# A change to a kernel

A Trainium2 kernel in Tile for eight cores. Each change is traced through the code before it is run; then its result is given, and at the end why.

## The inputs

From the reference program:

~~~python
D_MODEL = 1024
BATCH = 1
SEQ = 1024
DEPTH = 1
M_HEADS = 4
M_QK_DIM = 128
M_V_DIM = 256
M_QK = M_HEADS * M_QK_DIM
M_WIDTH = M_HEADS * M_V_DIM
M_CHUNK = 64
CONV_WIDTH = 4
A_HEADS = 8
A_HEAD_DIM = 64
A_V_DIM = 2 * A_HEAD_DIM
A_QK = A_HEADS * 2 * A_HEAD_DIM
A_WIDTH = A_HEADS * A_V_DIM
Q_BLOCK = 128
ROPE_THETA = 500000.0
ROPE_DIMS = A_HEAD_DIM // 4
EPS = 1e-6
SPLIT_SIZES = (2 * M_QK, M_WIDTH, 4 * M_HEADS, M_WIDTH, M_WIDTH, A_QK, A_QK, A_WIDTH, A_WIDTH, 2 * D_MODEL)
IN_COLS = sum(SPLIT_SIZES)
kernel_name = "hybrid_mlstm_diffattn_gated_block"
_drawn_inputs = setup_float32
def setup_float32(seed: int = 0) -> dict:
    key = jax.random.key(0)
    ks = jax.random.split(key, 16)
    f32 = jnp.float32
    nrm = lambda k, shp, s: (jax.random.normal(k, shp, f32) * s)
    x = nrm(ks[0], (BATCH, SEQ, D_MODEL), 1.0)
    pre_norm_g = 1.0 + nrm(ks[1], (DEPTH, D_MODEL), 0.02)
    w_in = nrm(ks[2], (DEPTH, D_MODEL, IN_COLS), D_MODEL ** -0.5)
    conv_w = nrm(ks[3], (DEPTH, CONV_WIDTH, 2 * M_QK), CONV_WIDTH ** -0.5)
    conv_b = nrm(ks[4], (DEPTH, 2 * M_QK), 0.02)
    f_base = jnp.linspace(3.0, 6.0, M_HEADS, dtype=f32)
    zero = jnp.zeros((M_HEADS,), f32)
    gate_base = jnp.stack([zero, f_base, zero, f_base])[None]
    gate_b = gate_base + nrm(ks[5], (DEPTH, 4, M_HEADS), 0.1)
    m_norm_g = 1.0 + nrm(ks[6], (DEPTH, M_WIDTH), 0.02)
    lambda_qk = nrm(ks[7], (DEPTH, 4, A_HEAD_DIM), 0.1)
    a_norm_g = 1.0 + nrm(ks[8], (DEPTH, A_V_DIM), 0.02)
    w_branch_m = nrm(ks[9], (DEPTH, M_WIDTH, D_MODEL), M_WIDTH ** -0.5)
    w_branch_a = nrm(ks[10], (DEPTH, A_WIDTH, D_MODEL), A_WIDTH ** -0.5)
    b_merge = nrm(ks[11], (DEPTH, 2 * D_MODEL), 0.02)
    w_out = nrm(ks[12], (DEPTH, D_MODEL, D_MODEL), D_MODEL ** -0.5)
    post_norm_g = 1.0 + nrm(ks[13], (DEPTH, D_MODEL), 0.02)
    return {"x": x, "pre_norm_g": pre_norm_g, "w_in": w_in, "conv_w": conv_w, "conv_b": conv_b,
            "gate_b": gate_b, "m_norm_g": m_norm_g, "lambda_qk": lambda_qk, "a_norm_g": a_norm_g,
            "w_branch_m": w_branch_m, "w_branch_a": w_branch_a, "b_merge": b_merge, "w_out": w_out,
            "post_norm_g": post_norm_g}
def setup_float32(seed=0):
    import zlib
    import numpy as np
    out = dict(_drawn_inputs(seed))
    spreads = {}
    factors = {'conv_b': 7.969, 'm_norm_g': 7.125, 'a_norm_g': 4.69, 'b_merge': 8.0, 'post_norm_g': 3.88}
    for name, (base, spread) in spreads.items():
        noise = np.random.default_rng([zlib.crc32(name.encode()), seed]).standard_normal(out[name].shape)
        drawn = base * np.exp(spread * noise) if base else spread * noise
        out[name] = __import__('jax').numpy.asarray(drawn.astype(out[name].dtype))
    for name, factor in factors.items():
        out[name] = (out[name] * factor).astype(out[name].dtype)
    return out
def setup_inputs():
    return {k: jnp.asarray(v).astype(jnp.bfloat16) for k, v in setup_float32(0).items()}
~~~

## The kernel

This version passes the check below. Parts that the changes do not touch are left out, as marked.

~~~python
import numpy as np
import concourse.bass as bass
import concourse.tile as tile
from concourse import mybir
from concourse.masks import make_identity
from concourse.kernels.custom_comms.mesh import tile_mesh_alltoall_device
from concourse.replica_groups import get_cc_xor_peer_info
F32 = mybir.dt.float32
BF = mybir.dt.bfloat16
ALU = mybir.AluOpType
ACTF = mybir.ActivationFunctionType
AX = mybir.AxisListType
GROUPS = [list(range(8))]
EPS = 1e-6
LAM_INIT = 0.2
def input_shard_spec():
    return {}
def bc(ap, axis, n):
    u = ap.unsqueeze(axis)
    shape = list(u.shape)
    shape[axis] = n
    return u.to_broadcast(shape)
def rope_tables():
    inv = 500000.0 ** (-np.arange(0, 16, 2, dtype=np.float32) / 16.0)
    ang = np.arange(1024, dtype=np.float32)[:, None] * inv[None, :]
    cs = np.stack([np.cos(ang), np.sin(ang)], axis=1).astype(np.float32)
    return np.ascontiguousarray(cs.reshape(8, 128, 2, 8).transpose(1, 2, 0, 3))
def kernel(tc, ins, outs):
    nc = tc.nc
    V, S, G, T, SY = nc.vector, nc.scalar, nc.gpsimd, nc.tensor, nc.sync
    out = outs[0]
    pid = nc.partition_id()
    x, w_in = ins["x"], ins["w_in"]
    head = pid // 2
# ... lines 35 to 41 stand in the diff
        tc.psum_pool(name="ps", bufs=1) as pp,
    ):
        def mm(name="mm"):
            return pp.tile([128, 512], F32, name=name, tag="mm", bufs=2)
        def tpt():
            return pp.tile([128, 1024], BF, name="tp", tag="tp", bufs=1)
        xt = cp.tile([128, 8, 1024], BF, name="xt", tag="xt")
        xr = x[0].rearrange("(t p) d -> p t d", p=128)
        wTq = cp.tile([128, 8, 1, 128], BF, name="wTq", tag="wTq")
        wTg = cp.tile([128, 8, 2, 128], BF, name="wTg")
        wN = cp.tile([128, 8, 912], BF, name="wN", tag="wN")
        wN1, wN2 = wN[:, :, 0:400], wN[:, :, 400:912]
        def wcol(off, n=128):
            return w_in[0, :, bass.ds(off, n)].rearrange("(k p) c -> p k c", p=128)
        g8r = cp.tile([8, 128], BF, name="g8r")
        cw_b = cp.tile([128, 4], BF, name="cw_b")
        cb_r = cp.tile([1, 128], BF, name="cb_r")
        rope = cp.tile([128, 2, 8, 8], F32, name="rope")
        gb_b = cp.tile([128, 4], BF, name="gb_b")
        bm_b = cp.tile([128, 2], BF, name="bm_b")
        ng_b = cp.tile([128, 2], BF, name="ng_b")
        lqk_b = cp.tile([128, 4, 64], BF, name="lqk_b")
        xo = cp.tile([128, 1024], BF, name="xo")
        pg_b = cp.tile([128, 1024], BF, name="pg_b")
        SY.dma_start(out=xt[:, 0, :], in_=xr[:, 0, :])
        S.dma_start(out=xt[:, 1, :], in_=xr[:, 1, :])
        SY.dma_start(out=g8r[:], in_=ins["pre_norm_g"][0].rearrange("(k p) -> k p", p=128))
        SY.dma_start(out=xt[:, 2, :], in_=xr[:, 2, :])
        for b in range(3):
            SY.dma_start(out=wN1[:, :, b * 128:(b + 1) * 128], in_=wcol(4112 + 1024 * b + pid * 128))
        SY.dma_start(out=wN1[:, :, 384:400], in_=w_in[0, :, 2048:2064].rearrange("(k p) c -> p k c", p=128))
        SY.dma_start(out=xt[:, 3, :], in_=xr[:, 3, :])
        SY.dma_start(out=gb_b[:], in_=ins["gate_b"][0:1, :, bass.ds(head, 1)].rearrange("o g h -> o (g h)").to_broadcast([128, 4]))
        SY.dma_start(out=xt[:, 4:6, :], in_=xr[:, 4:6, :])
        SY.dma_start(out=xt[:, 6:8, :], in_=xr[:, 6:8, :])
        SY.dma_start(out=wTq[:, :, 0, :], in_=wcol(qkoff))
        SY.dma_start(out=cw_b[:], in_=ins["conv_w"][0, :, bass.ds(qkoff, 128)].rearrange("j c -> c j"))
        SY.dma_start(out=cb_r[:], in_=ins["conv_b"][0:1, bass.ds(qkoff, 128)])
        SY.dma_start(out=lqk_b[:], in_=ins["lambda_qk"][0:1].rearrange("o a b -> o (a b)").to_broadcast([128, 256]))
# ... lines 81 to 83 left out
        SY.dma_start(out=ng_b[:, 0:1], in_=ins["m_norm_g"][0:1, bass.ds(pid * 128, 128)].rearrange("o c -> c o"))
        SY.dma_start(out=ng_b[:, 1:2], in_=ins["a_norm_g"][0:1, :].rearrange("o c -> c o"))
        SY.dma_start(out=rope[:], in_=rope_dram[:])
# ... lines 87 to 91 left out
        SY.dma_start(out=w_ba[:], in_=ins["w_branch_a"][0].rearrange("(k p) c -> p k c", p=128))
        w_bm = cp.tile([128, 8, 1024], BF, name="w_bm")
        SY.dma_start(out=w_bm[:], in_=ins["w_branch_m"][0].rearrange("(k p) c -> p k c", p=128))
        SY.dma_start(out=xo[:], in_=x[0, bass.ds(pid * 128, 128), :])
        SY.dma_start(out=pg_b[:], in_=ins["post_norm_g"][0:1, :].to_broadcast([128, 1024]))
        ident = cp.tile([128, 128], BF, name="ident")
# ... lines 98 to 100 left out
        identf = cp.tile([128, 128], F32, name="identf")
        onesf = cp.tile([128, 128], F32, name="onesf")
# ... lines 103 to 105 left out
        tri = cp.tile([128, 2, 128], BF, name="tri")
# ... lines 107 to 111 left out
        def warmup(n):
            for _ in range(n):
                T.matmul(warm[:, 0:128], ident[:], ident[:], start=True, stop=True)
        gcol = cp.tile([128, 8], F32, name="gcol")
# ... lines 116 to 118 left out
        xnT = cp.tile([128, 8, 1024], BF, name="xnT", tag="xnT")
        def xsq(t):
            junk = wp.tile([128, 1024], BF, name="junk", tag="b2", bufs=3)
            if t == 0:
                V.scalar_tensor_tensor(junk[:], xt[:, t, :], 1.0 / 1024, xt[:, t, :], ALU.mult, ALU.mult,
                                       accum_out=ssq[:, t:t + 1])
            else:
                S.activation(junk[:], xt[:, t, :], ACTF.Square, scale=1.0 / 32, accum_out=ssq[:, t:t + 1])
        def xrs(t):
            G.tensor_scalar(var[:, t:t + 1], ssq[:, t:t + 1], EPS, None, ALU.add)
            G.tensor_tensor(rst[:, t:t + 1], var[:, t:t + 1], mhalf[:, 0:1], ALU.pow)
        def xdg(t):
            dg = wp.tile([128, 128], BF, name="dg", bufs=3)
            V.tensor_scalar(dg[:], ident[:], rst[:, t:t + 1], None, ALU.mult)
            return dg
        def xtrans(t, dg):
            tx = pp.tile([128, 8, 128], F32, name="tx", tag="S", bufs=2)
            for k in range(8):
                T.matmul(tx[:, k, :], xt[:, t, k * 128:(k + 1) * 128], dg[:], start=True, stop=True)
            return tx
        def xevac(t, tx):
            V.tensor_tensor(xnT[:, :, t * 128:(t + 1) * 128], tx[:], bc(gcol[:], 2, 128), ALU.mult)
        qk2 = cp.tile([128, 2, 1024], BF, name="qk2", tag="qk2")
        qpad = cp.tile([128, 1028], BF, name="qpad", tag="qpad")
        mine = cp.tile([128, 1024], BF, name="mine", tag="hx")
        theirs = cp.tile([128, 1024], BF, name="theirs", tag="hb")
        V.memset(qpad[:, 0:2], 0.0)
        V.memset(qpad[:, 1026:1028], 0.0)
        def proj_T(w, b, hf):
            ps = mm()
            for k in range(8):
                T.matmul(ps[:], w[:, k, b, :], xnT[:, k, hf * 512:(hf + 1) * 512], start=(k == 0), stop=(k == 7))
            return ps
        def qk_proj(hf):
            ps = proj_T(wTq, 0, hf)
            S.copy(qpad[:, 2 + hf * 512:2 + (hf + 1) * 512], ps[:])
        aqk = cp.tile([128, 8, 2, 128], BF, name="aqk", tag="aqk")
        av = cp.tile([128, 8, 129], BF, name="av")
        V.memset(av[:, :, 128:129], 1.0)
        gn = cp.tile([128, 8, 4], F32, name="gn")
        gb = cp.tile([128, 4], F32, name="gb")
        def natural(t):
            ps = mm()
            for k in range(8):
                T.matmul(ps[:, 0:400], xnT[:, k, t * 128:(t + 1) * 128], wN1[:, k, :], start=(k == 0), stop=(k == 7))
            return ps
        def nevac(t, ps):
            S.copy(aqk[:, t].rearrange("p b c -> p (b c)"), ps[:, 0:256])
# ... lines 167 to 326 stand in the diff
            qv = aqk[:, ts_].rearrange("p t b (c d) -> p t (b c) d", c=2)
            x1, x2 = qv[:, :, :, 0:8], qv[:, :, :, 8:16]
            r1 = wp.tile([128, 4, 4, 8], F32, name="r1")
            r2 = wp.tile([128, 4, 4, 8], F32, name="r2")
            r3 = wp.tile([128, 4, 4, 8], F32, name="r3")
            r4 = wp.tile([128, 4, 4, 8], F32, name="r4")
            V.tensor_tensor(r1[:], x1, cosb, ALU.mult)
            G.tensor_tensor(r2[:], x2, sinb, ALU.mult)
            V.tensor_tensor(r3[:], x2, cosb, ALU.mult)
# ... lines 336 to 341 stand in the diff
                    T.transpose(tp[:, t * 128:(t + 1) * 128], aqk[:, hf * 4 + t, i, :], ident[:])
                V.tensor_copy(qkT[:, i, hf * 512:(hf + 1) * 512], tp[:, 0:512])
        def conv(hf):
            ps = mm("cv")
            for j in range(4):
                T.matmul(ps[:], cdg[:, j, :], qpad[:, hf * 512 + j:hf * 512 + j + 512], start=(j == 0), stop=False)
            T.matmul(ps[:], cb_r[:], onesb[0:1, :], start=False, stop=True)
            th = wp.tile([128, 512], F32, name="th", tag="b2", bufs=3)
            S.activation(th[:], ps[:], ACTF.Tanh, scale=0.5)
            V.scalar_tensor_tensor(mine[:, hf * 512:(hf + 1) * 512], th[:], 1.0, ps[:], ALU.add, ALU.mult)
        mv = cp.tile([128, 8, 129], BF, name="mv")
        V.memset(mv[:, :, 128:129], 1.0)
        def mproj(g):
            ps = mm("mv")
            for t in range(4):
                for k in range(8):
# ... lines 358 to 425 stand in the diff
        def scan_step(step):
            pn = pp.tile([128, 2, 129], F32, name="pn", tag="tp", bufs=1)
            cs = (step, 7 - step)
            for d in range(2):
                c = cs[d]
                T.matmul(pn[:, d, 0:129], SD[:, d, c, :], mv[:, c, :], start=True, stop=(step == 0))
                if step > 0:
                    T.matmul(pn[:, d, 0:129], qw[:, d, c, :], Cb[:, d, c, :], start=False, stop=True)
            if step < 7:
                pc = mm("pc")
                for d in range(2):
                    c = cs[d]
                    T.matmul(pc[:, d * 129:d * 129 + 129], kw[:, d, c, :], mv[:, c, :], start=True, stop=True)
                for d in range(2):
                    c = cs[d]
                    cn = c + 1 if d == 0 else c - 1
                    if step == 0:
                        V.tensor_copy(Cb[:, d, cn, :], pc[:, d * 129:d * 129 + 129])
                    else:
                        V.scalar_tensor_tensor(Cb[:, d, cn, :], Cb[:, d, c, :], dec[:, d, c:c + 1],
                                               pc[:, d * 129:d * 129 + 129], ALU.mult, ALU.add)
# ... lines 447 to 450 left out
            V.tensor_tensor(dn[:], dn[:], guard[:, step, :], ALU.max)
            V.reciprocal(dn[:], dn[:])
            for d in range(2):
                c = cs[d]
                if step < 4:
                    S.activation(hm[:, c, :], pn[:, d, 0:128], ACTF.Copy, scale=dn[:, d:d + 1])
# ... lines 457 to 465 left out
        def scores(hf, k):
            Sp = pp.tile([128, 2, 512], F32, name="Sp", tag="S", bufs=2)
            for c in range(2):
                T.matmul(Sp[:, c, :], qkT[c * 64:(c + 1) * 64, 1, k * 128:(k + 1) * 128],
                         qkT[c * 64:(c + 1) * 64, 0, hf * 512:(hf + 1) * 512], start=True, stop=True)
            S.activation(PTs[hf][:, k].rearrange("p c s -> p (c s)"), Sp[:].rearrange("p c s -> p (c s)"),
                         ACTF.Exp, scale=0.125)
# ... lines 473 to 475 left out
        def onorm_a(t):
            V.tensor_scalar(orst[:, t:t + 1], ossq[:, t:t + 1], EPS, None, ALU.add)
            G.tensor_tensor(orst[:, t:t + 1], orst[:, t:t + 1], mhalf[:, 0:1], ALU.pow)
        def onorm_b(t):
            V.scalar_tensor_tensor(hb[:, t, :], oall[:, t, :], orst[:, t:t + 1], gzz[:, t, 1, :], ALU.mult, ALU.mult)
        def otrans(hf):
            tp = tpt()
            for t in range(4):
                T.transpose(tp[:, t * 128:(t + 1) * 128], hb[:, hf * 4 + t, :], ident[:])
            V.tensor_scalar(hbT[:, hf * 4:hf * 4 + 4, :].rearrange("p t s -> p (t s)"), tp[:, 0:512], ngc[:, 1:2], None, ALU.mult)
        def pv_mm(t):
            PT, q = PTs[t // 4], t % 4
            po = pp.tile([128, 2, 129], F32, name="po", tag="po" if t < 4 else "S", bufs=1 if t < 4 else 2)
            for c in range(2):
                for k in range(8):
                    T.matmul(po[:, c, :], PT[:, k, c, q * 128:(q + 1) * 128], av[:, k, :], start=(k == 0), stop=(k == 7))
            return po
        def pv_a(t, po):
            V.reciprocal(rall[:, t, :], po[:, :, 128])
            cf = wp.tile([128, 1], F32, name="cf")
            V.tensor_tensor(cf[:], rall[:, t, 1:2], neglam[:], ALU.mult)
            o0 = wp.tile([128, 128], F32, name="o0")
            S.activation(o0[:], po[:, 0, 0:128], ACTF.Copy, scale=rall[:, t, 0:1])
            return cf, o0
        def pv_b(t, po, cf, o0):
            V.scalar_tensor_tensor(oall[:, t, :], po[:, 1, 0:128], cf[:, 0:1], o0[:], ALU.mult, ALU.add)
            jk = wp.tile([128, 128], F32, name="jk")
            S.activation(jk[:], oall[:, t, :], ACTF.Square, scale=128 ** -0.5, accum_out=ossq[:, t:t + 1])
        def pv(t):
            po = pv_mm(t)
            cf, o0 = pv_a(t, po)
# ... lines 507 to 536 stand in the diff
        yT = cp.tile([128, 8, 128], BF, name="yT", tag="g8")
        okm = cp.tile([128, 16], F32, name="okm")
        okj = cp.tile([128, 16], F32, name="okj")
        okc = cp.tile([128, 1], F32, name="okc")
        oki = cp.tile([1, 1], mybir.dt.int32, name="oki")
        rflat = rall[:].rearrange("p t c -> p (t c)")
        def merge_gate(i, hf):
            ps = proj_T(wTg, i, hf)
            S.activation(gT[:, i, hf * 4:hf * 4 + 4, :].rearrange("p t s -> p (t s)"), ps[:], ACTF.Tanh,
                         scale=0.5, bias=bmh[:, i:i + 1])
        def branch(w, act, ps, ms):
            for m in ms:
                for k in range(8):
                    T.matmul(ps[:, m % 4 * 128:(m % 4 + 1) * 128], w[:, k, m * 128:(m + 1) * 128], act[:, k, :],
                             start=(k == 0), stop=(k == 7))
        def gated(i, hf, dst, ps):
            V.scalar_tensor_tensor(dst, gR[:, i, hf * 4:hf * 4 + 4, :].rearrange("p t s -> p (t s)"), 1.0, ps[:],
                                   ALU.add, ALU.mult)
        def yslice(tile_, hf):
# ... lines 556 to 564 stand in the diff
            V.tensor_scalar(mtot[:], mtot[:], EPS, None, ALU.add)
            G.tensor_tensor(mrst[:], mtot[:], mhalf[:, 0:4], ALU.pow)
            pv_b(4, po4, *c4)
            merge_gate(1, 0)
            po5 = pv_mm(5)
            for h in range(4):
                V.tensor_scalar(mdg[:, h, :], ident[:], mrst[:, h:h + 1], None, ALU.mult)
            pm = pp.tile([128, 4, 128], F32, name="pm", tag="po", bufs=1)
            T.matmul(pm[:], onesb[:, 0:128], mdg[:], start=True, stop=True)
# ... lines 574 to 576 left out
            for h in range(2):
                V.tensor_tensor(haN[:, h * 4:h * 4 + 4, :].rearrange("p (h b) s -> p h b s", b=2),
                                haRb[:, h * 4:h * 4 + 4, 0:128].rearrange("p (h b) s -> p h b s", b=2),
                                bc(pm[:, h * 2:h * 2 + 2, :], 2, 2), ALU.mult)
            onorm_b(4)
            merge_gate(1, 1)
# ... lines 583 to 585 left out
            tile_mesh_alltoall_device(tc, gR[:, 1], gT[:, 1], replica_groups=GROUPS, stream="g1")
# ... lines 587 to 606 left out
            with tc.If(okv < 2048):
                with tc.For_i(0, 8, 1) as t:
# ... lines 609 to 627 left out
                    tp = tpt()
# ... lines 629 to 631 left out
                    po = pp.tile([128, 2, 129], F32, name="pof", tag="po", bufs=1)
                    for k in range(8):
                        T.matmul(po[:, 0, 0:128], fb[:, 3, k * 128:(k + 1) * 128], av[:, k, 0:128], start=(k == 0), stop=(k == 7))
                    on = wp.tile([128, 128], F32, name="on", bufs=1)
# ... lines 636 to 674 left out
        with tc.collective(replica_groups=GROUPS, shared_outs=[every[:]], sems=2, stream="fin") as cc:
            for arm in tc.SwitchCoreId([mybir.EngineType.Pool, mybir.EngineType.SP], n=128):
                r = arm.logical % 8
                if r != 0:
                    peer = get_cc_xor_peer_info(arm.logical, r)
                    for n in range(2):
                        cc.remote_dma(every[:, n, r, :], yo[:, n, :], remote_sem=cc.sems[n], pid=peer.peer_pid,
                                      routing_id=peer.peer_routing_id, dma_engine_mask=peer.peer_dma_mask)
                else:
                    cc.wait_entry_barrier(synchronizes=[every[:]])
# ... lines 685 to 687 left out
                    for n in range(2):
                        cc.wait_inc(cc.sems[n], total, acquire=[every[:, n]])
                        SY.dma_start(out=outr[:, 1:8, n * 512:(n + 1) * 512], in_=every[:, n, 1:8])
~~~

## The check

Each version is built for the chip and then run in the instruction-level simulator with its race detector on. The run must end, and the outputs must be finite and agree with the reference within bounds. A version can fail by a data race, a semaphore race, a deadlock, NaN or inf, wrong values, a read of memory that it has not written, or a refusal by the build. The simulator fills memory that was never written with NaN and refuses most reads of bytes that still belong to an earlier tile. Tile gives a tile its slot at its first write; tiles of one tag take their slots in the order in which the code first writes them, while other ready work may be reordered; a deadlock over slots is found when the kernel is built.

## Change 1, to the kernel above

~~~diff
--- before.py
+++ after.py
@@ -35,7 +35,7 @@
     par = pid % 2
     qkoff = par * 512 + head * 128
     rope_dram = nc.inline_tensor(rope_tables(), name="rope_tab")
-    mw_dram = nc.dram_tensor("mw_rows", [2, 2, 8, 128], BF)
+    mw_dram = nc.dram_tensor("mw_rows", [2, 8, 128], BF)
     with (
         tc.sbuf_pool(name="const", bufs=1) as cp,
         tc.sbuf_pool(name="work", bufs=2) as wp,
@@ -167,160 +167,8 @@
             V.tensor_copy(av[:, t, 0:128], ps[:, 256:384])
             V.tensor_tensor(gn[:, t, :].unsqueeze(2), ps[:, 384:400].rearrange("p (g h) -> p g h", h=4)[:, :, bass.ds(head, 1)],
                             gb[:].unsqueeze(2), ALU.add)
-        with tc.manual_schedule(engines={mybir.EngineType.PE, mybir.EngineType.DVE, mybir.EngineType.Activation,
-                                         mybir.EngineType.Pool}):
-            warmup(30)
-            xsq(0)
-            xsq(1)
-            xrs(0)
-            tg = tpt()
-            T.transpose(tg[:, 0:8], g8r[:], ident[0:8, 0:8])
-            V.tensor_copy(gcol[:], tg[:, 0:8])
-            warmup(10)
-            tx0 = xtrans(0, xdg(0))
-            xrs(1)
-            xsq(2)
-            dg1 = xdg(1)
-            xevac(0, tx0)
-            warmup(10)
-            tx1 = xtrans(1, dg1)
-            xrs(2)
-            dg2 = xdg(2)
-            xevac(1, tx1)
-            tx2 = xtrans(2, dg2)
-            xevac(2, tx2)
-            warmup(30)
-            V.tensor_copy(gb[:], gb_b[:])
-            n0 = natural(0)
-            xsq(3)
-            n1 = natural(1)
-            nevac(0, n0)
-            xrs(3)
-            tx = xtrans(3, xdg(3))
-            pend = n1
-            for t in range(4, 9):
-                if t < 8:
-                    xsq(t)
-                    xrs(t)
-                xevac(t - 1, tx)
-                nt = natural(t - 2)
-                nevac(t - 3, pend)
-                pend = nt
-                if t < 8:
-                    tx = xtrans(t, xdg(t))
-            n7 = natural(7)
-            nevac(6, pend)
-            nevac(7, n7)
-            V.tensor_copy(identf[:], ident[:])
-            cw = cp.tile([128, 4], F32, name="cw")
-            V.tensor_copy(cw[:], cw_b[:])
-            cdg = cp.tile([128, 4, 128], BF, name="cdg", tag="cdg")
-            for j in range(4):
-                V.tensor_scalar(cdg[:, j, :], ident[:], cw[:, j:j + 1], None, ALU.mult)
-            lp = cp.tile([128, 2, 64], F32, name="lp")
-            V.tensor_tensor(lp[:], lqk_b[:, 0:4:2, :], lqk_b[:, 1:4:2, :], ALU.mult)
-            ls = cp.tile([128, 2], F32, name="ls")
-            V.tensor_reduce(ls[:], lp[:], axis=AX.X, op=ALU.add)
-            le = cp.tile([128, 2], F32, name="le")
-            S.activation(le[:], ls[:], ACTF.Exp)
-            neglam = cp.tile([128, 1], F32, name="neglam")
-            V.scalar_tensor_tensor(neglam[:], le[:, 1:2], -LAM_INIT, le[:, 0:1], ALU.add, ALU.subtract)
-            ngc = cp.tile([128, 2], F32, name="ngc")
-            V.tensor_scalar(ngc[:, 0:1], ng_b[:, 0:1], 0.25, None, ALU.mult)
-            V.tensor_scalar(ngc[:, 1:2], ng_b[:, 1:2], 0.5 * (1.0 - LAM_INIT), None, ALU.mult)
-            bmh = cp.tile([128, 2], F32, name="bmh")
-            V.tensor_scalar(bmh[:], bm_b[:], 0.5, None, ALU.mult)
-        fg = gn[:, :, 1:4:2]
-        ga_ = cp.tile([128, 8, 2], F32, name="ga_")
-        V.scalar_tensor_tensor(ga_[:], fg, -1.0, fg, ALU.mult, ALU.max)
-        S.activation(ga_[:], ga_[:], ACTF.Exp, scale=-1.0)
-        S.activation(ga_[:], ga_[:], ACTF.Ln, bias=1.0)
-        g4 = cp.tile([128, 4, 8], F32, name="g4")
-        V.scalar_tensor_tensor(g4[:, 0:2, :].rearrange("p d t -> p t d"), fg, 0.0, ga_[:], ALU.min, ALU.subtract)
-        V.tensor_copy(g4[:, 2:4, :].rearrange("p d t -> p t d"), gn[:, :, 0:4:2])
-        psq = pp.tile([128, 512], F32, name="psq", tag="po", bufs=1)
-        for q in range(4):
-            T.transpose(psq[0:8, q * 128:(q + 1) * 128], g4[:, q, :], identf[:])
-        g8 = cp.tile([8, 4, 128], F32, name="g8", tag="g8")
-        V.tensor_copy(g8[:], psq[0:8, :].rearrange("p (q s) -> p q s", q=4))
-        zz = cp.tile([8, 128], F32, name="zz")
-        V.memset(zz[:], 0.0)
-        F8 = cp.tile([8, 2, 128], F32, name="F8")
-        u8 = cp.tile([8, 2, 128], F32, name="u8")
-        cm8 = cp.tile([8, 2, 128], F32, name="cm8")
-        rev = slice(None, None, -1)
-        V.tensor_tensor_scan(F8[:, 0, :], g8[:, 0, :], zz[:], 0.0, ALU.add, ALU.add)
-        V.tensor_tensor_scan(F8[:, 1, rev], g8[:, 1, rev], zz[:], 0.0, ALU.add, ALU.add)
-        V.tensor_tensor(u8[:], g8[:, 2:4, :], F8[:], ALU.subtract)
-        V.tensor_tensor_scan(cm8[:, 0, :], u8[:, 0, :], zz[:], -3.0e38, ALU.max, ALU.add)
-        V.tensor_tensor_scan(cm8[:, 1, rev], u8[:, 1, rev], zz[:], -3.0e38, ALU.max, ALU.add)
-        ac = cp.tile([8, 4], F32, name="ac")
-        V.tensor_copy(ac[:, 0:1], F8[:, 0, 127:128])
-        V.tensor_copy(ac[:, 1:2], F8[:, 1, 0:1])
-        V.tensor_tensor(ac[:, 2:3], ac[:, 0:1], cm8[:, 0, 127:128], ALU.add)
-        V.tensor_tensor(ac[:, 3:4], ac[:, 1:2], cm8[:, 1, 0:1], ALU.add)
-        psr = pp.tile([128, 512], F32, name="psr", tag="po", bufs=1)
-        for q in range(4):
-            T.matmul(psr[0:1, q * 8:(q + 1) * 8], ac[:, q:q + 1], identf[0:8, 0:8], start=True, stop=True)
-        row = cp.tile([1, 4, 9], F32, name="row")
-        V.memset(row[:], 0.0)
-        V.tensor_copy(row[:, 0:2, 0:8], psr[0:1, 0:16].rearrange("p (d t) -> p d t", d=2))
-        gm = cp.tile([1, 16], F32, name="gm")
-        V.tensor_copy(gm[:], psr[0:1, 16:32])
-        V.tensor_tensor_scan(row[:, 2, 1:9], row[:, 0, 0:8], gm[:, 0:8], 0.0, ALU.add, ALU.max)
-        V.tensor_tensor_scan(row[:, 3, 7::-1], row[:, 1, 7::-1], gm[:, 15:7:-1], 0.0, ALU.add, ALU.max)
-        psb = pp.tile([128, 512], F32, name="psb", tag="po", bufs=1)
-        T.matmul(psb[:, 0:36], onesf[0:1, :], row[:].rearrange("p q t -> p (q t)"), start=True, stop=True)
-        T.matmul(psb[0:8, 64:65], row[:, 2, 0:8], onesf[0:1, 0:1], start=True, stop=True)
-        T.matmul(psb[0:8, 65:66], row[:, 3, 1:9], onesf[0:1, 0:1], start=True, stop=True)
-        bcst = cp.tile([128, 4, 9], F32, name="bcst")
-        V.tensor_copy(bcst[:], psb[:, 0:36].rearrange("p (q t) -> p q t", q=4))
-        ms8 = cp.tile([8, 2], F32, name="ms8")
-        V.tensor_copy(ms8[:], psb[0:8, 64:66])
-        A_bc = bcst[:, 0:2, 0:8]
-        mst = cp.tile([128, 2, 8], F32, name="mst")
-        men = cp.tile([128, 2, 8], F32, name="men")
-        V.tensor_copy(mst[:, 0, :], bcst[:, 2, 0:8])
-        V.tensor_copy(mst[:, 1, :], bcst[:, 3, 1:9])
-        V.tensor_copy(men[:, 0, :], bcst[:, 2, 1:9])
-        V.tensor_copy(men[:, 1, :], bcst[:, 3, 0:8])
-        M8 = cp.tile([8, 2, 128], BF, name="M8")
-        W8f = cp.tile([8, 2, 128], F32, name="W8f")
-        sc = 0.25 * 128 ** -0.5
-        for d in range(2):
-            V.tensor_scalar(M8[:, d, :], cm8[:, d, :], ms8[:, d:d + 1], -1.0, ALU.max, ALU.mult)
-            S.activation(W8f[:, d, :], M8[:, d, :], ACTF.Exp, bias=ms8[:, d:d + 1])
-        SY.dma_start(out=mw_dram[0].rearrange("d t s -> t d s"), in_=M8[:])
-        Mb = cp.tile([128, 2, 8, 128], BF, name="Mb", tag="wTq")
-        SY.dma_start(out=Mb[:].rearrange("p d t s -> p (d t s)"),
-                     in_=mw_dram[0].rearrange("d t s -> (d t s)").unsqueeze(0).to_broadcast([128, 2048]))
-        W8 = cp.tile([8, 2, 128], BF, name="W8")
-        V.tensor_scalar(W8[:], W8f[:], sc, None, ALU.mult)
-        SY.dma_start(out=mw_dram[1].rearrange("d t s -> t d s"), in_=W8[:])
-        Wb = cp.tile([128, 2, 8, 128], BF, name="Wb", tag="Wb")
-        SY.dma_start(out=Wb[:].rearrange("p d t s -> p (d t s)"),
-                     in_=mw_dram[1].rearrange("d t s -> (d t s)").unsqueeze(0).to_broadcast([128, 2048]))
-        FM8 = cp.tile([8, 2, 128], F32, name="FM8")
-        V.tensor_tensor(FM8[:], F8[:], M8[:], ALU.subtract)
-        psn = pp.tile([128, 512], F32, name="psn", tag="po", bufs=1)
-        for d in range(2):
-            T.transpose(psn[:, d * 8:(d + 1) * 8], u8[:, d, :], identf[0:8, 0:8])
-            T.transpose(psn[:, 16 + d * 8:24 + d * 8], FM8[:, d, :], identf[0:8, 0:8])
-        un = cp.tile([128, 2, 8], F32, name="un")
-        V.tensor_copy(un[:], psn[:, 0:16].rearrange("p (d t) -> p d t", d=2))
-        guard = cp.tile([128, 8, 2], F32, name="guard")
-        S.activation(guard[:, :, 0], psn[:, 16:24], ACTF.Exp, scale=-1.0)
-        S.activation(guard[:, ::-1, 1], psn[:, 24:32], ACTF.Exp, scale=-1.0)
-        am = cp.tile([128, 2, 8], F32, name="am")
-        V.tensor_tensor(am[:], A_bc, men[:], ALU.subtract)
-        kwt = cp.tile([128, 2, 8], F32, name="kwt")
-        V.tensor_tensor(kwt[:], am[:], un[:], ALU.add)
-        S.activation(kwt[:], kwt[:], ACTF.Exp)
-        dec = cp.tile([128, 2, 8], F32, name="dec")
-        V.tensor_tensor(dec[:], am[:], mst[:], ALU.add)
-        S.activation(dec[:], dec[:], ACTF.Exp)
         qkT = cp.tile([128, 2, 1024], BF, name="qkT", tag="qkT")
-        for hf in range(2):
+        def rope_rot(hf):
             ts_ = slice(hf * 4, hf * 4 + 4)
             cosb = bc(rope[:, 0, ts_, :], 2, 4)
             sinb = bc(rope[:, 1, ts_, :], 2, 4)
@@ -336,6 +184,7 @@
             G.tensor_tensor(r4[:], x1, sinb, ALU.mult)
             V.tensor_tensor(x1, r1[:], r2[:], ALU.subtract)
             V.tensor_tensor(x2, r3[:], r4[:], ALU.add)
+        def rope_T(hf):
             for i in range(2):
                 tp = tpt()
                 for t in range(4):
@@ -358,68 +207,42 @@
                     T.matmul(ps[:, t * 128:(t + 1) * 128], xnT[:, k, (g * 4 + t) * 128:(g * 4 + t + 1) * 128], wN2[:, k, 0:128],
                              start=(k == 0), stop=(k == 7))
             V.tensor_copy(mv[:, g * 4:g * 4 + 4, 0:128], ps[:].rearrange("p (t c) -> p t c", t=4))
-        qk_proj(0)
-        qk_proj(1)
-        conv(0)
-        conv(1)
-        with tc.collective(replica_groups=GROUPS, shared_outs=[theirs[:]], sems=1, stream="qk") as cc:
-            for arm in tc.SwitchCoreId([mybir.EngineType.Pool], n=128):
-                peer = get_cc_xor_peer_info(arm.logical, 1)
-                cc.remote_dma(theirs[:], mine[:], remote_sem=cc.sems[0], pid=peer.peer_pid,
-                              routing_id=peer.peer_routing_id, dma_engine_mask=peer.peer_dma_mask)
-                cc.wait_inc(cc.sems[0], bin(get_cc_xor_peer_info(arm.logical ^ 1, 1).peer_dma_mask).count("1"),
-                            acquire=[theirs[:]], expected_ns=2000)
-        V.tensor_copy(qk2[:, bass.ds(par, 1), :].rearrange("p o s -> p (o s)"), mine[:])
-        V.tensor_copy(qk2[:, bass.ds(1 - par, 1), :].rearrange("p o s -> p (o s)"), theirs[:])
-        mproj(0)
-        mproj(1)
         gzz = cp.tile([128, 8, 2, 128], BF, name="gzz")
+        ozp = {}
+        def gates_mm(t):
+            if t % 2 == 0:
+                ozp[t // 2] = pp.tile([128, 2, 512], F32, name="oz", tag="S", bufs=2)
+            for k in range(8):
+                T.matmul(ozp[t // 2][:, t % 2, 0:384], xnT[:, k, t * 128:(t + 1) * 128], wN2[:, k, 128:512],
+                         start=(k == 0), stop=(k == 7))
         def gates_z(u):
-            ps = pp.tile([128, 2, 512], F32, name="oz", tag="S", bufs=2)
-            for j in range(2):
-                for k in range(8):
-                    T.matmul(ps[:, j, 0:384], xnT[:, k, (2 * u + j) * 128:(2 * u + j + 1) * 128], wN2[:, k, 128:512],
-                             start=(k == 0), stop=(k == 7))
+            ps = ozp[u]
             tz = wp.tile([128, 2, 384], BF, name="tz")
             S.activation(tz[:], ps[:, :, 0:384], ACTF.Tanh, scale=0.5)
             gz = gzz[:, 2 * u:2 * u + 2]
             V.scalar_tensor_tensor(gz.rearrange("p t b c -> p t (b c)"), tz[:, :, 128:384], 1.0, ps[:, :, 128:384],
                                    ALU.add, ALU.mult)
             V.scalar_tensor_tensor(gz[:, :, 0, :], tz[:, :, 0:128], 1.0, gz[:, :, 0, :], ALU.add, ALU.mult)
-        for u in range(4):
-            gates_z(u)
-        qs, kT = qk2[:, 0, :], qk2[:, 1, :]
+        mst = cp.tile([128, 2, 8], F32, name="mst")
+        men = cp.tile([128, 2, 8], F32, name="men")
+        M8 = cp.tile([8, 2, 128], BF, name="M8")
+        W8f = cp.tile([8, 2, 128], F32, name="W8f")
+        sc = 0.25 * 128 ** -0.5
+        W8 = cp.tile([8, 2, 128], BF, name="W8")
+        Wb = cp.tile([128, 2, 8, 128], BF, name="Wb", tag="Wb")
+        FM8 = cp.tile([8, 2, 128], F32, name="FM8")
+        un = cp.tile([128, 2, 8], F32, name="un")
+        guard = cp.tile([128, 8, 2], F32, name="guard")
+        am = cp.tile([128, 2, 8], F32, name="am")
+        kwt = cp.tile([128, 2, 8], F32, name="kwt")
+        dec = cp.tile([128, 2, 8], F32, name="dec")
         Eb = cp.tile([128, 2, 8, 128], BF, name="Eb", tag="Eb")
         qw = cp.tile([128, 2, 8, 128], BF, name="qw")
         SD = cp.tile([128, 2, 8, 128], BF, name="SD", tag="qpad")
         kn = cp.tile([128, 8, 128], BF, name="kn", tag="kn")
         kw = cp.tile([128, 2, 8, 128], BF, name="kw")
-        tp = tpt()
-        for t in range(8):
-            T.transpose(tp[:, t * 128:(t + 1) * 128], kT[:, t * 128:(t + 1) * 128], ident[:])
-        V.tensor_copy(kn[:].rearrange("p t s -> p (t s)"), tp[:])
-        for d in range(2):
-            V.tensor_tensor(Mb[:, d], Mb[:, d], bc(tri[:, d, :], 1, 8), ALU.add)
-        ST = cp.tile([128, 1024], BF, name="ST", tag="aqk")
-        for hf in range(2):
-            ps = mm("st")
-            for t in range(4):
-                tt = hf * 4 + t
-                T.matmul(ps[:, t * 128:(t + 1) * 128], kT[:, tt * 128:(tt + 1) * 128], qs[:, tt * 128:(tt + 1) * 128],
-                         start=True, stop=True)
-            V.tensor_scalar(ST[:, hf * 512:(hf + 1) * 512], ps[:], sc, None, ALU.mult)
-        for d in range(2):
-            for t in range(8):
-                S.activation(Eb[:, d, t, :], Mb[:, d, t, :], ACTF.Exp, bias=un[:, d, t:t + 1])
-            V.tensor_tensor(SD[:, d].rearrange("p t s -> p (t s)"), ST[:], Eb[:, d].rearrange("p t s -> p (t s)"), ALU.mult)
-        for d in range(2):
-            V.tensor_tensor(qw[:, d].rearrange("p t s -> p (t s)"), qs, Wb[:, d].rearrange("p t s -> p (t s)"), ALU.mult)
-        for step in range(7):
-            for d in range(2):
-                c = step if d == 0 else 7 - step
-                (V if d == 0 else G).tensor_scalar(kw[:, d, c, :], kn[:, c, :], kwt[:, d, c:c + 1], None, ALU.mult)
-        Cb = cp.tile([128, 2, 8, 129], BF, name="Cb", tag="qk2")
-        hm = cp.tile([128, 8, 128], F32, name="hm", tag="Eb")
+        Cb = cp.tile([128, 2, 8, 129], BF, name="Cb", tag="wTq")
+        hm = cp.tile([128, 8, 128], F32, name="hm")
         hg = cp.tile([128, 8, 128], BF, name="hg", tag="kn")
         hx = cp.tile([128, 8, 65], F32, name="hx", tag="hx")
         hxb = hx[:].bitcast(BF)
@@ -507,30 +330,10 @@
             pv_b(t, po, cf, o0)
             onorm_a(t)
             onorm_b(t)
-        for t in range(8):
-            scores(0, t)
-            if t >= 2:
-                scan_step(t - 2)
-        scan_step(6)
-        scan_step(7)
-        w_o = cp.tile([128, 8, 1024], BF, name="w_o", tag="wN")
-        SY.dma_start(out=w_o[:], in_=ins["w_out"][0].rearrange("(k p) c -> p k c", p=128))
-        tp = tpt()
-        for t in (3, 4, 2, 5, 1, 6, 0, 7):
-            T.transpose(tp[:, t * 128:(t + 1) * 128], hg[:, t, :], ident[:])
-        V.tensor_scalar(hxb[:, :, 0:128], tp[:].rearrange("p (t s) -> p t s", t=8), ngc[:, 0:1], None, ALU.mult)
-        haR = cp.tile([128, 8, 65], F32, name="haR")
-        tile_mesh_alltoall_device(tc, haR[:], hx[:], replica_groups=GROUPS, stream="ha")
-        for q in range(4):
-            scores(1, 2 * q)
-            scores(1, 2 * q + 1)
-            pv(q)
-        otrans(0)
         mtot = cp.tile([128, 4], F32, name="mtot")
         mrst = cp.tile([128, 4], F32, name="mrst")
         mdg = cp.tile([128, 4, 128], BF, name="mdg", tag="cdg")
         haN = cp.tile([128, 8, 128], BF, name="haN", tag="Wb")
-        haRb = haR[:].bitcast(BF)
         gT = cp.tile([128, 2, 8, 128], BF, name="gT")
         gR = cp.tile([128, 2, 8, 128], BF, name="gR", tag="aqk")
         ya = cp.tile([128, 8, 128], F32, name="ya", tag="qk2")
@@ -556,9 +359,259 @@
             return tile_[:, hf * 4:hf * 4 + 4, :].rearrange("p t s -> p (t s)")
         with tc.manual_schedule(engines={mybir.EngineType.PE, mybir.EngineType.DVE, mybir.EngineType.Activation,
                                          mybir.EngineType.Pool}):
+            warmup(30)
+            xsq(0)
+            xsq(1)
+            xrs(0)
+            tg = tpt()
+            T.transpose(tg[:, 0:8], g8r[:], ident[0:8, 0:8])
+            V.tensor_copy(gcol[:], tg[:, 0:8])
+            warmup(10)
+            tx0 = xtrans(0, xdg(0))
+            xrs(1)
+            xsq(2)
+            dg1 = xdg(1)
+            xevac(0, tx0)
+            warmup(10)
+            tx1 = xtrans(1, dg1)
+            xrs(2)
+            dg2 = xdg(2)
+            xevac(1, tx1)
+            tx2 = xtrans(2, dg2)
+            xevac(2, tx2)
+            warmup(30)
+            V.tensor_copy(gb[:], gb_b[:])
+            n0 = natural(0)
+            xsq(3)
+            n1 = natural(1)
+            nevac(0, n0)
+            xrs(3)
+            tx = xtrans(3, xdg(3))
+            pend = n1
+            for t in range(4, 9):
+                if t < 8:
+                    xsq(t)
+                    xrs(t)
+                xevac(t - 1, tx)
+                nt = natural(t - 2)
+                nevac(t - 3, pend)
+                pend = nt
+                if t < 8:
+                    tx = xtrans(t, xdg(t))
+            rope_rot(0)
+            rope_T(0)
+            n7 = natural(7)
+            nevac(6, pend)
+            nevac(7, n7)
+            V.tensor_copy(identf[:], ident[:])
+            cw = cp.tile([128, 4], F32, name="cw")
+            V.tensor_copy(cw[:], cw_b[:])
+            cdg = cp.tile([128, 4, 128], BF, name="cdg", tag="cdg")
+            for j in range(4):
+                V.tensor_scalar(cdg[:, j, :], ident[:], cw[:, j:j + 1], None, ALU.mult)
+            lp = cp.tile([128, 2, 64], F32, name="lp")
+            V.tensor_tensor(lp[:], lqk_b[:, 0:4:2, :], lqk_b[:, 1:4:2, :], ALU.mult)
+            ls = cp.tile([128, 2], F32, name="ls")
+            V.tensor_reduce(ls[:], lp[:], axis=AX.X, op=ALU.add)
+            le = cp.tile([128, 2], F32, name="le")
+            S.activation(le[:], ls[:], ACTF.Exp)
+            neglam = cp.tile([128, 1], F32, name="neglam")
+            V.scalar_tensor_tensor(neglam[:], le[:, 1:2], -LAM_INIT, le[:, 0:1], ALU.add, ALU.subtract)
+            ngc = cp.tile([128, 2], F32, name="ngc")
+            V.tensor_scalar(ngc[:, 0:1], ng_b[:, 0:1], 0.25, None, ALU.mult)
+            V.tensor_scalar(ngc[:, 1:2], ng_b[:, 1:2], 0.5 * (1.0 - LAM_INIT), None, ALU.mult)
+            bmh = cp.tile([128, 2], F32, name="bmh")
+            V.tensor_scalar(bmh[:], bm_b[:], 0.5, None, ALU.mult)
+            fg = gn[:, :, 1:4:2]
+            ga_ = cp.tile([128, 8, 2], F32, name="ga_")
+            V.scalar_tensor_tensor(ga_[:], fg, -1.0, fg, ALU.mult, ALU.max)
+            S.activation(ga_[:], ga_[:], ACTF.Exp, scale=-1.0)
+            S.activation(ga_[:], ga_[:], ACTF.Ln, bias=1.0)
+            g4 = cp.tile([128, 4, 8], F32, name="g4")
+            V.scalar_tensor_tensor(g4[:, 0:2, :].rearrange("p d t -> p t d"), fg, 0.0, ga_[:], ALU.min, ALU.subtract)
+            V.tensor_copy(g4[:, 2:4, :].rearrange("p d t -> p t d"), gn[:, :, 0:4:2])
+            qk_proj(0)
+            psq = pp.tile([128, 512], F32, name="psq", tag="po", bufs=1)
+            for q in range(4):
+                T.transpose(psq[0:8, q * 128:(q + 1) * 128], g4[:, q, :], identf[:])
+            g8 = cp.tile([8, 4, 128], F32, name="g8", tag="g8")
+            V.tensor_copy(g8[:], psq[0:8, :].rearrange("p (q s) -> p q s", q=4))
+            zz = cp.tile([8, 128], F32, name="zz")
+            V.memset(zz[:], 0.0)
+            F8 = cp.tile([8, 2, 128], F32, name="F8")
+            u8 = cp.tile([8, 2, 128], F32, name="u8")
+            cm8 = cp.tile([8, 2, 128], F32, name="cm8")
+            rev = slice(None, None, -1)
+            V.tensor_tensor_scan(F8[:, 0, :], g8[:, 0, :], zz[:], 0.0, ALU.add, ALU.add)
+            V.tensor_tensor_scan(F8[:, 1, rev], g8[:, 1, rev], zz[:], 0.0, ALU.add, ALU.add)
+            V.tensor_tensor(u8[:], g8[:, 2:4, :], F8[:], ALU.subtract)
+            V.tensor_tensor_scan(cm8[:, 0, :], u8[:, 0, :], zz[:], -3.0e38, ALU.max, ALU.add)
+            V.tensor_tensor_scan(cm8[:, 1, rev], u8[:, 1, rev], zz[:], -3.0e38, ALU.max, ALU.add)
+            ac = cp.tile([8, 4], F32, name="ac")
+            V.tensor_copy(ac[:, 0:1], F8[:, 0, 127:128])
+            V.tensor_copy(ac[:, 1:2], F8[:, 1, 0:1])
+            V.tensor_tensor(ac[:, 2:3], ac[:, 0:1], cm8[:, 0, 127:128], ALU.add)
+            V.tensor_tensor(ac[:, 3:4], ac[:, 1:2], cm8[:, 1, 0:1], ALU.add)
+            qk_proj(1)
+            rope_rot(1)
+            psr = pp.tile([128, 512], F32, name="psr", tag="po", bufs=1)
+            for q in range(4):
+                T.matmul(psr[0:1, q * 8:(q + 1) * 8], ac[:, q:q + 1], identf[0:8, 0:8], start=True, stop=True)
+            row = cp.tile([1, 4, 9], F32, name="row")
+            V.memset(row[:], 0.0)
+            V.tensor_copy(row[:, 0:2, 0:8], psr[0:1, 0:16].rearrange("p (d t) -> p d t", d=2))
+            gm = cp.tile([1, 16], F32, name="gm")
+            V.tensor_copy(gm[:], psr[0:1, 16:32])
+            V.tensor_tensor_scan(row[:, 2, 1:9], row[:, 0, 0:8], gm[:, 0:8], 0.0, ALU.add, ALU.max)
+            V.tensor_tensor_scan(row[:, 3, 7::-1], row[:, 1, 7::-1], gm[:, 15:7:-1], 0.0, ALU.add, ALU.max)
+            conv(0)
+            psb = pp.tile([128, 512], F32, name="psb", tag="po", bufs=1)
+            T.matmul(psb[:, 0:36], onesf[0:1, :], row[:].rearrange("p q t -> p (q t)"), start=True, stop=True)
+            T.matmul(psb[0:8, 64:65], row[:, 2, 0:8], onesf[0:1, 0:1], start=True, stop=True)
+            T.matmul(psb[0:8, 65:66], row[:, 3, 1:9], onesf[0:1, 0:1], start=True, stop=True)
+            bcst = cp.tile([128, 4, 9], F32, name="bcst")
+            V.tensor_copy(bcst[:], psb[:, 0:36].rearrange("p (q t) -> p q t", q=4))
+            ms8 = cp.tile([8, 2], F32, name="ms8")
+            V.tensor_copy(ms8[:], psb[0:8, 64:66])
+            A_bc = bcst[:, 0:2, 0:8]
+            for d in range(2):
+                V.tensor_scalar(M8[:, d, :], cm8[:, d, :], ms8[:, d:d + 1], -1.0, ALU.max, ALU.mult)
+            V.tensor_tensor(FM8[:], F8[:], M8[:], ALU.subtract)
+            conv(1)
+            psn = pp.tile([128, 512], F32, name="psn", tag="po", bufs=1)
+            for d in range(2):
+                T.transpose(psn[:, d * 8:(d + 1) * 8], u8[:, d, :], identf[0:8, 0:8])
+                T.transpose(psn[:, 16 + d * 8:24 + d * 8], FM8[:, d, :], identf[0:8, 0:8])
+            V.tensor_copy(un[:], psn[:, 0:16].rearrange("p (d t) -> p d t", d=2))
+            mb = []
+            for h in range(2):
+                pb_ = pp.tile([128, 4, 2, 128], F32, name="mb", tag="S", bufs=2)
+                mb.append(pb_)
+                for i in range(4):
+                    T.matmul(pb_[:, i], ident[:], tri[:], start=True, stop=False)
+                    for d in range(2):
+                        c = 4 * h + i if d == 0 else 7 - 4 * h - i
+                        T.matmul(pb_[:, i, d, :], ident[0:8, c:c + 1].to_broadcast([8, 128]), M8[:, d, :], start=False, stop=(d == 1))
+            with tc.collective(replica_groups=GROUPS, shared_outs=[theirs[:]], sems=1, stream="qk") as cc:
+                for arm in tc.SwitchCoreId([mybir.EngineType.Pool], n=128):
+                    peer = get_cc_xor_peer_info(arm.logical, 1)
+                    cc.remote_dma(theirs[:], mine[:], remote_sem=cc.sems[0], pid=peer.peer_pid,
+                                  routing_id=peer.peer_routing_id, dma_engine_mask=peer.peer_dma_mask)
+                    cc.wait_inc(cc.sems[0], bin(get_cc_xor_peer_info(arm.logical ^ 1, 1).peer_dma_mask).count("1"),
+                                acquire=[theirs[:]], expected_ns=2000)
+            for d in range(2):
+                S.activation(W8f[:, d, :], M8[:, d, :], ACTF.Exp, bias=ms8[:, d:d + 1])
+            V.tensor_scalar(W8[:], W8f[:], sc, None, ALU.mult)
+            SY.dma_start(out=mw_dram[:].rearrange("d t s -> t d s"), in_=W8[:])
+            SY.dma_start(out=Wb[:].rearrange("p d t s -> p (d t s)"),
+                         in_=mw_dram[:].rearrange("d t s -> (d t s)").unsqueeze(0).to_broadcast([128, 2048]))
+            rope_T(1)
+            def expE(step):
+                for d in range(2):
+                    c = step if d == 0 else 7 - step
+                    S.activation(Eb[:, d, c, :], mb[step // 4][:, step % 4, d, :], ACTF.Exp, bias=un[:, d, c:c + 1])
+            for step in range(4):
+                expE(step)
+            S.activation(guard[:, :, 0], psn[:, 16:24], ACTF.Exp, scale=-1.0)
+            S.activation(guard[:, ::-1, 1], psn[:, 24:32], ACTF.Exp, scale=-1.0)
+            V.tensor_copy(mst[:, 0, :], bcst[:, 2, 0:8])
+            V.tensor_copy(mst[:, 1, :], bcst[:, 3, 1:9])
+            V.tensor_copy(men[:, 0, :], bcst[:, 2, 1:9])
+            V.tensor_copy(men[:, 1, :], bcst[:, 3, 0:8])
+            V.tensor_tensor(am[:], A_bc, men[:], ALU.subtract)
+            V.tensor_tensor(kwt[:], am[:], un[:], ALU.add)
+            V.tensor_tensor(dec[:], am[:], mst[:], ALU.add)
+            S.activation(kwt[:], kwt[:], ACTF.Exp)
+            S.activation(dec[:], dec[:], ACTF.Exp)
+            for step in range(4, 8):
+                expE(step)
+            mproj(0)
+            mproj(1)
+            gates_mm(2)
+            gates_mm(3)
+            V.tensor_copy(qk2[:, bass.ds(par, 1), :].rearrange("p o s -> p (o s)"), mine[:])
+            V.tensor_copy(qk2[:, bass.ds(1 - par, 1), :].rearrange("p o s -> p (o s)"), theirs[:])
+            qs, kT = qk2[:, 0, :], qk2[:, 1, :]
+            tp = tpt()
+            for t in range(8):
+                T.transpose(tp[:, t * 128:(t + 1) * 128], kT[:, t * 128:(t + 1) * 128], ident[:])
+            ST = cp.tile([128, 1024], BF, name="ST", tag="aqk")
+            for q in range(2):
+                ps = mm("st")
+                for i, tt in enumerate((2 * q, 2 * q + 1, 6 - 2 * q, 7 - 2 * q)):
+                    T.matmul(ps[:, i * 128:(i + 1) * 128], kT[:, tt * 128:(tt + 1) * 128], qs[:, tt * 128:(tt + 1) * 128],
+                             start=True, stop=True)
+                for i in range(2):
+                    o = (2 * q if i == 0 else 6 - 2 * q) * 128
+                    V.tensor_scalar(ST[:, o:o + 256], ps[:, i * 256:(i + 1) * 256], sc, None, ALU.mult)
+            def mkSD(q):
+                for d in range(2):
+                    o = 2 * q if d == 0 else 6 - 2 * q
+                    V.tensor_tensor(SD[:, d, o:o + 2].rearrange("p t s -> p (t s)"), ST[:, o * 128:(o + 2) * 128],
+                                    Eb[:, d, o:o + 2].rearrange("p t s -> p (t s)"), ALU.mult)
+            def mkkw(step):
+                for d in range(2):
+                    c = step if d == 0 else 7 - step
+                    (V if d == 0 else G).tensor_scalar(kw[:, d, c, :], kn[:, c, :], kwt[:, d, c:c + 1], None, ALU.mult)
+            def mkqw(d):
+                V.tensor_tensor(qw[:, d].rearrange("p t s -> p (t s)"), qs, Wb[:, d].rearrange("p t s -> p (t s)"), ALU.mult)
+            V.tensor_copy(kn[:].rearrange("p t s -> p (t s)"), tp[:])
+            mkSD(0)
+            mkkw(0)
+            gates_z(1)
+            gates_mm(4)
+            scan_step(0)
+            mkqw(0)
+            mkqw(1)
+            mkkw(1)
+            mkSD(1)
+            gates_mm(5)
+            gates_z(2)
+            scan_step(1)
+            mkkw(2)
+            mkSD(2)
+            gates_mm(0)
+            scan_step(2)
+            mkkw(3)
+            mkSD(3)
+            gates_mm(1)
+            gates_z(0)
+            scan_step(3)
+            for step in range(4, 7):
+                mkkw(step)
+            gates_mm(6)
+            scan_step(4)
+            gates_mm(7)
+            gates_z(3)
+            scan_step(5)
+            scores(0, 0)
+            scores(0, 1)
+            scan_step(6)
+            scores(0, 2)
+            scores(0, 3)
+            scan_step(7)
+            scores(0, 4)
+            scores(0, 5)
+            w_o = cp.tile([128, 8, 1024], BF, name="w_o", tag="wN")
+            SY.dma_start(out=w_o[:], in_=ins["w_out"][0].rearrange("(k p) c -> p k c", p=128))
+            tp = tpt()
+            for t in (3, 4, 2, 5, 1, 6, 0, 7):
+                T.transpose(tp[:, t * 128:(t + 1) * 128], hg[:, t, :], ident[:])
+            V.tensor_scalar(hxb[:, :, 0:128], tp[:].rearrange("p (t s) -> p t s", t=8), ngc[:, 0:1], None, ALU.mult)
+            haR = cp.tile([128, 8, 65], F32, name="haR")
+            tile_mesh_alltoall_device(tc, haR[:], hx[:], replica_groups=GROUPS, stream="ha")
+            scores(0, 6)
+            scores(0, 7)
             merge_gate(0, 0)
-            merge_gate(0, 1)
-            tile_mesh_alltoall_device(tc, gR[:, 0], gT[:, 0], replica_groups=GROUPS, stream="g0")
+            for q in range(4):
+                scores(1, 2 * q)
+                scores(1, 2 * q + 1)
+                pv(q)
+                if q == 1:
+                    merge_gate(0, 1)
+                    tile_mesh_alltoall_device(tc, gR[:, 0], gT[:, 0], replica_groups=GROUPS, stream="g0")
+            otrans(0)
+            haRb = haR[:].bitcast(BF)
             po4 = pv_mm(4)
             c4 = pv_a(4, po4)
             V.tensor_tensor(mtot[:], haR[:, 0:8:2, 64], haR[:, 1:8:2, 64], ALU.add)
~~~

### Trace

1. Hunks in order.
 - `mw_dram` shrinks from [2,2,8,128] to [2,8,128].
 - The prologue and gate chain move into the later `manual_schedule`. The rope loop splits into `rope_rot` and `rope_T`.
 - `gates_z` splits into `gates_mm` plus `gates_z` through dict `ozp` (PSUM tag "S").
 - `Mb` (tag "wTq") disappears; PSUM tiles `mb` (tag "S") replace it. `Cb` moves from tag "qk2" to "wTq". `hm` leaves tag "Eb" for its own slot.
 - The "qk" collective, the scan, the scores and the "ha" all-to-all move into the manual block, with `merge_gate(0, ·)` earlier.

2. Names. `scan_step`, `conv`, `pv_a` and `gates_z` close over `cdg`, `neglam`, `ngc`, `bmh` and `haR`, now assigned later in the same function. Each is assigned before the first call: `cdg` before `conv(0)`, `bmh` before `merge_gate(0, 0)`, `ngc` before the `hxb` scaling, `neglam` before `pv(0)`. `haRb` is set before its use after `pm`. No name is missing in the printed lines.

3. PSUM banks. "mm" 2×1, "tp" 1, "S" 2×2, "po" 1: eight banks. `mb` is 4·2·128·4 = 4096 bytes, two banks, as `tx` and `oz` are. No growth. The tag of `warm` is in left-out lines and is not altered.

4. Does the mask accumulation lose partial sums? Within `mb`, i=0 and i=1 share a bank. For i=0: `ident × tri` with start=True writes 256 columns, then d=0 and d=1 add with start=False on 128 columns each. Then i=1's start=True clears the bank's bits, but not data, and group 0 is finished; nothing adds to i=0 again. The Trainium skill's PSUM page says `first_mm` clears bits over the bank, not data, and that the last-matmul flag has no effect on hardware, so on a chip d=0 lacking stop=True is harmless. The groups are strictly consecutive.

5. Is the K=8 matmul right? `ident[0:8, c:c+1].to_broadcast([8, 128])` is a stationary [8,128] of column c; the product with `M8[:, d, :]` is row c of M8 on all 128 partitions. Both are bf16, partitions start at 0, the output is 128 columns. The zero column step lies inside the range -1023 to 1024 that the Trainium skill's tensor-engine page gives for fast weight load. The old path broadcast M8[c] from DRAM and added `tri`; the value is the same, now summed in fp32.

6. `expE` indices. step 0: `mb[0][:, 0]`, c=0 and 7; the build has h=0,i=0: c=0 and 7. step 5: `mb[1][:, 1]`, c=5 and 2; build 4+1=5 and 7-4-1=2. step 7: 7 and 0. All agree. `un` is copied before any `expE`.

7. Slots of "S": tx0..tx7, mb0, mb1, oz(1), oz(2), oz(0), oz(3), Sp... oz(1) at `gates_mm(2)` needs mb0, read last by `expE(3)`, issued earlier. oz(2) at `gates_mm(4)` needs mb1: `expE(7)`, earlier. oz(0) needs oz(1): `gates_z(1)` stands before. oz(3) at `gates_mm(6)` needs oz(2): `gates_z(2)` stands before. `scores(0, 0)` needs oz(0): `gates_z(0)` done; `scores(0, 1)` needs oz(3): `gates_z(3)` stands before. No waiter precedes its releaser.

8. Slots of "mm". `natural(7)` comes after rope work while n6 is pending; it needs n5's slot, freed by `nevac(5)` in trip t=8. Then qk_proj, conv, mproj, st and pc each have the evacuation right after the fill. No third live tile appears.

9. "tp" and "po". The `kT` transposes hold "tp" until `V.tensor_copy(kn...)`; `scan_step(0)`'s `pn` comes after that copy, and the ST copies ahead of it wait only on `st` matmuls, which come before `pn` on PE. psq, psr, psb and psn follow one another on "po"; psb's last reads are `bcst` and `ms8`. psn is held until the two `guard` activations; the next "po" tile is `pv(0)`, long after.

10. Conv padding: `conv(0)` reads columns 0 to 514; `qk_proj(1)` writes 514 onward and precedes it. `conv(1)` ends at 1026, covered by the memset. Rope: `rope_rot(0)` needs aqk 0..3, evacuated by `nevac(5)`; `rope_rot(1)` follows `nevac(7)`.

11. SBUF tags. `Cb` on "wTq" is first written in `scan_step(0)`, after `qk_proj(1)` read wTq. SD on "qpad" follows `conv(1)`. ST on "aqk" follows `rope_T(1)`; `gR` follows `mkSD(3)`. `hm`, written at step 0 while Eb still feeds `mkSD(1..3)`, would have clashed under "Eb"; it now has its own slot. `hg` on "kn": `hm` takes steps below 4, and `mkkw(4..6)` stand before `scan_step(4)`. The line of `hg`'s first write is left out, but its order is consistent with that placement.

12. Scan operands. ST: q=0 places tt 0,1 at 0 and 6,7 at 768; q=1 places 2,3 at 256 and 4,5 at 512. Complete. `mkSD(0)` gives c=0,1 and 6,7, for steps 0 and 1. `mkSD(1)` precedes step 2, `mkSD(2)` step 4, `mkSD(3)` step 6. `mkqw` precedes step 1, the first to read qw. `mkkw(s)` precedes step s. For gzz at step 4, c=4,3 need `gates_z(2)` and `gates_z(1)`, both done; step 6, c=6,1 needs `gates_z(3)` and `gates_z(0)`, done.

13. Collective on Pool. `cc.wait_inc` holds the Pool queue until the peer's data comes. The send needs `mine`, made by `conv(1)` on DVE; the Pool operations DVE needed, in `rope_rot(1)`, stand earlier. Both peers send before waiting, so no cross-core cycle forms. "theirs" is the first tile of "hb". The later streams "ha" and "g0" keep their relative order and have distinct names.

14. DRAM bounce. W8 is written to `mw_dram[:]` as "t d s" and read back flat as d t s, 2048 elements, matching Wb. Both are SY DMAs, whose issue order is not completion order; Tile must put a semaphore on this read-after-write from its access history. The expressions overlap exactly. No printed line uses the dropped index.

15. SBUF space. `hm` adds 4096 bytes, "wTq" grows from 4096 to 4128, "qk2" shrinks from 4128 to 4096: net +4096. The total cannot be formed, since the tiles of lines 87 to 118 and 457 to 475 are partly unseen. This remains the main doubt.

16. Early gates. `merge_gate(0, 0)` reads wTg, xnT and bmh, all ready; gT has its own tag. The g0 all-to-all follows `merge_gate(0, 1)`, so both halves of gT[:, 0] are written.

17. Forecast: no printed line leads to a failure. The riskiest new access is `hm` beside a live Eb, closed by its own allocation, with the `mb` accumulation closed by consecutive groups. What remains is space for 4 KiB and unseen scan lines. A pass is expected.

Verdict before the run: it passes the check (chance of passing: 77 in 100).

### Result

The version passed the check.

## Why change 1 passed

A near version deadlocked:

~~~text
concourse.bass_interp.DeadlockException: Deadlock detected!
Tile every_2052 (needed by I-2056, InstRemoteDMABroadcastHostgenTriggerAnt from kernel.py::728) is waiting for a slot of tag 'xt' of pool 'const' (bufs=1); all of that tag's slots are held by w_ba_151.
Tile w_o_1416 (needed by I-1417, InstDMACopy from kernel.py::596) is waiting for a slot of tag 'wN' of pool 'const' (bufs=1); all of that tag's slots are held by wN_113.
Tile Cb_215 (needed by I-1163, InstTensorCopy from kernel.py::266) is waiting for a slot of tag 'qk2' of pool 'const' (bufs=1); all of that tag's slots are held by qk2_183.
[cut]
~~~

From that version to this one:

~~~diff
--- before.py
+++ after.py
@@ -242,6 +242,6 @@
         kn = cp.tile([128, 8, 128], BF, name="kn", tag="kn")
         kw = cp.tile([128, 2, 8, 128], BF, name="kw")
-        Cb = cp.tile([128, 2, 8, 129], BF, name="Cb", tag="qk2")
-        hm = cp.tile([128, 8, 128], F32, name="hm", tag="Eb")
+        Cb = cp.tile([128, 2, 8, 129], BF, name="Cb", tag="wTq")
+        hm = cp.tile([128, 8, 128], F32, name="hm")
         hg = cp.tile([128, 8, 128], BF, name="hg", tag="kn")
         hx = cp.tile([128, 8, 65], F32, name="hx", tag="hx")
~~~

It could most easily have broken at the first writes of `Cb` and `hm`. The check above states the rule that a tile gets its slot at its first write; with `bufs=1` it waits there until the earlier tile of its tag is released. Inside `manual_schedule` the listed engines keep the written order.

`Cb` is first written in `scan_step(0)` on DVE. Under tag "qk2" it needs `qk2` released, but `mkqw(0)` and `mkqw(1)` still read `qs` (`qk2[:, 0, :]`) and stand after `scan_step(0)` on the same DVE queue. So DVE would wait for its own later instruction. The message names this pair: "Tile Cb_215 … waiting for a slot of tag 'qk2' … held by qk2_183". The waits of `every` and `w_o` are likely consequences.

Here `tag="wTq"` puts `Cb` behind `wTq`, whose last reader is `qk_proj(1)`; `Mb`, its former tenant, is gone. In the kernel before change 1 the shared tag was safe because both `qw` multiplies stood before the first scan step.

`hm` under "Eb" is likely a second cycle: it is written in `scan_step(0)`, while `mkSD(1)` to `mkSD(3)` still read `Eb`. The cut message does not show it.

On a chip. No chip run of this version is shown, and a pass in the simulator leaves that open.

The trace in hindsight. The forecast was right. Step 11 decided it: `Cb` after `qk_proj(1)`, `hm` apart from the live `Eb`. It does not mention that "qk2" would have deadlocked through `mkqw`.

Step 13 is false: "`cc.wait_inc` holds the Pool queue until the peer's data comes". It executes nothing and holds no engine; later accesses of `theirs`, here its copy into `qk2`, wait. Step 2 is false in saying `gates_z` closes over the names "now assigned later": it reads `ozp`, `wp` and `gzz`, all set earlier. The printed lines of `scan_step` read none of those names either; `conv` reads `cdg`, `pv_a` reads `neglam`, and `otrans` and `merge_gate`, which the step does not list, read `ngc` and `bmh`. Step 10's `nevac(5)` is later than needed: `nevac(3)` already writes the last of aqk 0..3.

Step 12's gate timing, step 11's `hg` and step 13's later "hb" tile rest on left-out lines. The pass settles step 15's space doubt.

To carry over. When a scan is interleaved with the preparation of its operands under a manual schedule, check for each tile sharing a slot that no reader of the earlier tenant stands behind the new tile's first write in the queue of an engine that keeps the written order, or waits for that write or for work behind it.
